# A change to a kernel

A Trainium2 kernel in raw Bass. Each change is traced through the code before it is run; then its result is given, and at the end why.

## The inputs

From the reference program:

~~~python
D_MODEL = 1024
BATCH = 1
SEQ = 256
DEPTH = 1
DEC_BATCH = 8
DEC_SEQ = 8
PAST_LEN = 2048
PAGE_SIZE = 128
GLA_HEADS = 4
GLA_DK = D_MODEL // 8
GLA_DV = D_MODEL // 4
GLA_KEY = GLA_HEADS * GLA_DK
GLA_VAL = GLA_HEADS * GLA_DV
GATE_RANK = 16
GATE_NORMALIZER = 16.0
GLA_CHUNK = 64
RMS_EPS = 1e-6
POOL_GROUPS = 4
POOL_WIDTH = D_MODEL // 2
POOL_GC = POOL_WIDTH // POOL_GROUPS
POOL_WINDOWS = (2, 4, 8, 16)
POOL_WMAX = 16
POOL_BUF = POOL_WMAX - 1
N_EXPERTS = 32
TOP_K = 4
D_FF = D_MODEL
SWIGLU_LIMIT = 7.0
GLU_ALPHA = 1.702
MOE_BLOCK = 128
LN_EPS = 1e-5
DEEPNORM_ALPHA = (2.0 * DEPTH) ** 0.25
DEEPNORM_BETA = (8.0 * DEPTH) ** -0.25
IN_SIZES = (GLA_KEY, GLA_KEY, GLA_VAL, GATE_RANK, GLA_VAL, POOL_WIDTH, D_MODEL, D_MODEL)
N_IN = sum(IN_SIZES)
kernel_name = 'gla_pool_gated_moe_deepnorm_step'
~~~

The reference program's inputs, by name, type and shape:

~~~text
x_prompt: float32 [1, 256, 1024]
x_sample: float32 [8, 8, 1024]
state_gla: float32 [1, 8, 4, 128, 256]
state_pool: float32 [1, 8, 15, 512]
w_in: float32 [1, 1024, 5648]
w_gk2: float32 [1, 16, 512]
b_gk: float32 [1, 512]
gla_norm_w: float32 [1, 256]
w_branch_gla: float32 [1, 1024, 1024]
w_pool_grp: float32 [1, 4, 128, 128]
pool_scale: float32 [1, 512]
w_branch_pool: float32 [1, 512, 1024]
b_gates: float32 [1, 2048]
w_out: float32 [1, 1024, 1024]
ln1_g: float32 [1, 1024]
ln1_b: float32 [1, 1024]
w_router: float32 [1, 1024, 32]
b_router: float32 [1, 32]
w_gu: float32 [1, 32, 1024, 2048]
b_gu: float32 [1, 32, 2048]
w_down: float32 [1, 32, 1024, 1024]
b_down: float32 [1, 32, 1024]
ln2_g: float32 [1, 1024]
ln2_b: float32 [1, 1024]
~~~

## The kernel

This version passes the check below. Parts that the changes do not touch are left out, as marked.

~~~python
from contextlib import ExitStack
import concourse.bass as bass
from concourse import mybir
D = 1024
KC = D // 128
NP, B, L = 256, 8, 8
NS = B * L
NT = NP + NS
HEADS, DK, DV = 4, 128, 256
C = 64
PBUF = 15
NE, TOPK = 32, 4
CAP = 64
# ... lines 14 to 27 left out
WIDE = 2 * UNIT
# ... lines 29 to 37 left out
UP_UNITS, DOWN_UNITS = KC // 2, KC // 4
# ... lines 39 to 132 left out
RES = 3840
# ... lines 134 to 137 left out
SLOT_T = 8376
WS = 8696
# ... lines 140 to 143 left out
MX = 14336
RT = 14344
ACTT = 14848
LISTS = ACTT
U1 = 15360
BDR = 15872
GWT = 16896
# ... lines 151 to 153 left out
SAMPLE_T = MX + 184
def build(nc, x_p, x_s, state_gla, state_pool, w_gk2, w_grp,
# ... lines 156 to 163 left out
    with ExitStack() as ctx:
        def sem(name):
            return ctx.enter_context(nc.semaphore(name))
        f32r = mybir.dt.float32r
        with nc.sbuf_tensor("under_x", [128, G], f32), nc.sbuf_tensor("x_alone", [128, KC * NT], f32) as x_alone:
            pass
        with nc.sbuf_tensor("arena_r", [128, ARENA], f32r) as ar_r, \
                nc.sbuf_tensor("ring_r", [128, MORE_AT, UNIT], f32r) as ring_r:
            pass
        ar = ctx.enter_context(nc.sbuf_tensor("arena", [128, ARENA], f32))
        ring = ctx.enter_context(nc.sbuf_tensor("ring", [128, MORE_AT, UNIT], f32))
        with nc.sbuf_tensor("alone_r", [128, WIDE], f32r) as alone_r:
            pass
        alone = ctx.enter_context(nc.sbuf_tensor("alone", [128, WIDE], f32))
# ... lines 178 to 180 left out
        ps = [ctx.enter_context(nc.psum_tensor(f"bank{i}", [128, 512], f32)) for i in range(8)]
        def reg(at, n, *dims, p=128, p0=0):
            v = ar[p0:p0 + p, at:at + n]
            if len(dims) == 1:
                v = v.rearrange("p (a b) -> p a b", a=dims[0])
            if len(dims) == 2:
                v = v.rearrange("p (a b c) -> p a b c", a=dims[0], b=dims[1])
            return v
# ... lines 189 to 207 left out
        xr = reg(VR, 3 * D, 3)
# ... lines 209 to 227 left out
        up_pad = reg(BB, 4 * (PBUF + NP), 4)
# ... lines 229 to 238 left out
        pool_out_s = ar[0:NS, SS:SS + 512]
        ln1 = (reg(KR, D), reg(BB, D))
        ln2 = (alone[:, 0:D], alone[:, D:2 * D])
        ln2_both = (alone[:, 2 * D:2 * D + 512], alone[:, 2 * D + 512:3 * D])
# ... lines 243 to 247 left out
        bdn_rows = ar[0:3 * NE, BDR:BDR + D]
        bdn_parts = ar_r[0:3 * NE, RES:RES + D]
        gw3 = reg(SLOT_T, 9 * NE, 3, 3)
        gwt = ar_r[0:3 * NE, GWT:GWT + NT]
# ... lines 252 to 255 left out
        y = reg(Y, 3 * D, 3)
        hrow = y
        h_parts = ([ar_r[:, HIGH_H + t * D:HIGH_H + (t + 1) * D] for t in range(3)],
                   [ar_r[:, at:at + D] for at in (LOW0, LOW1, LOW2)])
# ... lines 260 to 263 left out
        actt = reg(ACTT, 512, KC)
# ... lines 265 to 269 left out
        res_parts = (ar_r[:, RES:RES + D], ar_r[:, BDR:BDR + D])
        slot_t = (ar_r[:, SLOT_T:SLOT_T + NT], ar_r[:, GWT:GWT + NT])
        slot_w = reg(WS, 2)
# ... lines 273 to 281 left out
        st6 = reg(MISC, 12, 2)
        mv = reg(MISC + 12, 2)
        rstd = reg(MISC + 14, 1)
        eps_rms = reg(MISC + 16, 1)
        eps_ln = reg(MISC + 17, 1)
        idxf = reg(MISC + 22, 8)
        sm = reg(MISC + 30, 3 * TOPK, 3)
# ... lines 289 to 294 stand in the diff
        top24 = ar[0:1, LISTS + 4 * NID:LISTS + 4 * NID + RANKS]
        low = ar[0:1, LISTS + 4 * NID + RANKS:LISTS + 4 * NID + 2 * RANKS]
        filled = {i: sem(f"slot{i}_filled") for i in [*range(RING), *range(RING, MORE_AT + MORE, 2)]}
        bank_full = [sem(f"bank{i}_full") for i in range(8)]
        bank_free = [sem(f"bank{i}_free") for i in range(8)]
        x_in = [sem(f"x_in{i}") for i in range(2)]
        alone_in = sem("alone_in")
# ... lines 302 to 372 left out
        ln2_packed = sem("ln2_packed")
        last_down = sem("last_down")
        out_high = sem("out_high")
        out_ready = sem("out_ready")
        last_pieces = sem("last_pieces")
# ... lines 378 to 399 left out
        res_high = sem("res_high")
# ... lines 401 to 405 left out
        slot_ready = sem("slot_ready")
        up_used = sem("up_used")
        down_used = sem("down_used")
# ... lines 409 to 500 left out
        ex = [ps[(i + EX0) % 8] for i in range(8)]
        held = [(ex[5], ex[6]), (ex[7], ex[0])]
        both = ex[1]
# ... lines 504 to 507 left out
        def _(sp):
# ... lines 509 to 542 left out
            def wait_used(n, m=None):
# ... lines 544 to 547 left out
                sp.wait_ge(up_used if was_up else down_used, count)
# ... lines 549 to 561 left out
            for n, after in FIRST_UNITS:
                if after is not None:
                    sp.wait_ge(*full(after))
# ... lines 565 to 589 left out
            with sp.If(count > 0):
                with sp.Fori(0, count) as b:
                    e = sp.value_load(later[0:1, 1, ds(b, 1)], min_val=0, max_val=NE - 1)
                    sp.wait_ge(down_used, b * DOWN_UNITS + NE * DOWN_UNITS)
                    for j in range(EXP_UNITS):
                        load_unit(j < UP_UNITS, e, j if j < UP_UNITS else j - UP_UNITS, LATER_AT + j)
            for t, half, done, count in ((0, 0, y_final_0, 1), (1, 0, y_final, 1), (1, 1, y_final, 2), (0, 1, y_final_0, 2)):
                f0 = half * 512
                sp.wait_ge(done, count)
                sp.dma_start(y_p[0, t * 128:(t + 1) * 128, f0:f0 + 512], y[:, t, f0:f0 + 512]).then_inc(y_stored, 16)
            sp.wait_ge(y_final, 3)
            sp.dma_start(y_s.rearrange("b s d -> (b s) d")[:, 0:512], y[0:NS, 2, 0:512]).then_inc(y_stored, 16)
# ... lines 602 to 605 left out
        def _(pool):
# ... lines 607 to 640 left out
            pool.dma_start(ln1[0], ln1_g[0:1, :].broadcast_to([128, D])).then_inc(ln1_in, 16)
            pool.dma_start(ln1[1], ln1_b[0:1, :].broadcast_to([128, D])).then_inc(ln1_in, 16)
            pool.wait_ge(*full(("lg", 1)))
            pool.dma_start(lists, c_lists).then_inc(late_in, 16)
            for i in range(3):
                pool.dma_start(bdn_rows[i * NE:(i + 1) * NE, :], b_down[0, :, :]).then_inc(bdn_in, 16)
            pool.dma_start(y[NS:NS + 1, 2, :], ln2_g[0:1, :]).then_inc(ln2_in, 16)
            pool.dma_start(y[NS + 32:NS + 33, 2, :], ln2_b[0:1, :]).then_inc(ln2_in, 16)
            pool.wait_ge(ln2_kept, 4)
            for i in range(4):
                rows = slice(i % 2 * NS, (i % 2 + 1) * NS)
                nc.gpsimd.tensor_copy(ln2_both[i // 2][rows, :], ln2[i // 2][rows, i % 2 * 512:(i % 2 + 1) * 512])                    .then_inc(ln2_packed, 1)
                pool.wait_ge(ln2_packed, i + 1)
            first, second = y[:, 0, 0:512], y[:, 0, 512:]
            pool.wait_ge(whitened, 1)
            nc.gpsimd.tensor_tensor(first, first, ln2[0][:, 0:512], ALU.mult).then_inc(y_gained, 1)
            pool.wait_ge(y_gained, 1)
            nc.gpsimd.tensor_tensor(first, first, ln2[1][:, 0:512], ALU.add).then_inc(y_final_0, 1)
            pool.wait_ge(whitened, 2)
            nc.gpsimd.tensor_tensor(second, second, ln2[0][:, 512:], ALU.mult).then_inc(gained, 1)
            pool.wait_ge(stored, 16 * 2)
            pool.wait_ge(ln2_in, 32)
        @block.tensor
        def _(pe):
# ... lines 665 to 673 left out
            def weights_times(kind, i, rhs, chunks=KC, per_unit=2, between=None):
# ... lines 675 to 678 left out
                f0 = (i % per_unit) * 128
                for c in range(chunks):
                    if between is not None:
                        between(c)
                    for a, b in THREE:
                        last = mm(o[:, 0:NT], w[a][:, c, f0:f0 + 128], rhs[b][:, c, :],
# ... lines 685 to 740 left out
            def samples_times(kind, s, acts, counted=None):
                name = (kind + "s", s)
                o = claim(name)
                for c in range(KC):
                    if counted is not None:
                        pe.wait_ge(counted, c + 1)
                    for side in range(2):
                        w = unit(kind, 2 * s + side).rearrange("p (c n) -> p c n", c=KC)
                        last = mm(o[side * NS:(side + 1) * NS, 0:256], acts[c][:, NP:NT], w[:, c, :],
# ... lines 750 to 782 left out
            for h in range(HEADS):
# ... lines 784 to 806 left out
                for vc in range(2):
                    o = outs[vc]
                    f0 = h * DV + vc * 128
# ... lines 810 to 812 left out
                    for c in range(1, NP // C):
                        last = mm(o[:, c * C:(c + 1) * C], sp_st[:, h % 2, c - 1, vc * 128:(vc + 1) * 128],
                                  q[:, h, c * C:(c + 1) * C], start=False, stop=c == NP // C - 1,
                                  skip_group_check=True)
# ... lines 817 to 863 left out
            def turn_h(t, h_count):
                n = TILES[t][1]
                for half in range(2):
                    pe.wait_ge(h_ready, h_count + half)
                    o = claim(("ht", t, half))
                    for c in range(4):
                        f0 = (4 * half + c) * 128
# ... lines 871 to 891 left out
            def turn_block(j):
                pe.wait_ge(freed(("out", j, 1)), NO[("out", j, 1)] // 8 + 1)
                o = claim(("xb", j))
                for c in range(2):
                    f0 = j * 256 + c * 128
# ... lines 897 to 910 left out
            def last_rows(half):
                mm(ex[(6, 5)[half]][:, :], oh1, hrow[:, 1, half * 512:(half + 1) * 512], start=False, stop=True,
                   skip_group_check=True).then_inc(gathered, 1)
# ... lines 914 to 986 left out
            def gather_four(half):
                for c in range(4):
                    f0 = (4 * half + c) * 128
# ... lines 990 to 1002 left out
            def expert_up(where, block, gathers=None, between=(), after=(1, 3)):
                for j in range(UP_UNITS):
                    if gathers is not None and j % 2 == 0:
                        pe.wait_ge(xgt_ready, 2 * gathers - 1 + j // 2)
                    pos, landing = where(j)
                    pe.wait_ge(*landing)
                    w = slot_view(pos).rearrange("p (c n) -> p c n", c=2)
                    for c in range(2):
                        for i in range(2):
                            for side in range(2):
                                last = mm(ex[i][side * CAP:(side + 1) * CAP, :],
                                          xgt[:, 2 * j + c, block * CAP:(block + 1) * CAP],
                                          w[:, c, i * D + side * 512:i * D + (side + 1) * 512],
                                          start=j == 0 and c == 0, stop=j == UP_UNITS - 1 and c == 1)
                    last.then_inc(up_used, 1)
                    if between and j in after:
                        between[after.index(j)]()
            def turn_up(idx):
                pe.wait_ge(hg_ready, idx + 1)
                for c in range(4):
                    nc.tensor.transpose(ex[2][:, c * 128:(c + 1) * 128], hg[:, c * 128:(c + 1) * 128], ident)
                pe.wait_ge(hu_ready, idx + 1)
                for c in range(4):
                    last = nc.tensor.transpose(ex[3][:, c * 128:(c + 1) * 128], hu[:, c * 128:(c + 1) * 128], ident)
                last.then_inc(turned, 1)
            def expert_down(idx, where, between=None):
                pe.wait_ge(act_ready, idx + 1)
                for j in range(DOWN_UNITS):
# ... lines 1031 to 1033 left out
                    for c in range(4):
                        for side in range(2):
                            last = mm(ex[4][side * CAP:(side + 1) * CAP, :], actt[:, 4 * j + c, :],
                                      w[:, c, side * 512:(side + 1) * 512], start=j == 0 and c == 0,
                                      stop=j == DOWN_UNITS - 1 and c == 3)
                    last.then_inc(down_used, 1)
                    if j == 0 and between is not None:
                        between()
            def units(is_up, e, m=None):
                def where(j):
                    n = UNIT_SEQ[(is_up, e, j)]
                    return place(n), landed(n, m)
                return where
            def scatter(pair, of_quad, blocks, part):
                pe.wait_ge(res_ready, blocks)
                pe.wait_ge(slot_ready, pair + 1)
                for i in range(3 * part, 3 * part + 3):
                    t, half = i // 2, i % 2
                    t0 = (0, 128, NT - 128)[t]
                    if i >= 3:
                        pe.wait_ge(added, pair * 6 + i - 2)
                    for a in range(2):
                        last = mm(ex[5 + i % 3][:, :], slot_t[of_quad][:, t0:t0 + 128],
                                  res_parts[a][:, half * 512:(half + 1) * 512], start=a == 0, stop=a == 1)
                    last.then_inc(pieces, 1)
# ... lines 1059 to 1065 left out
            def down_bias(part):
# ... lines 1067 to 1070 left out
                for i in range(3 * part, 3 * part + 3):
                    t0 = (0, 128, NT - 128)[i // 2]
                    f0 = i % 2 * 512
                    if i >= 3:
                        pe.wait_ge(yb_used, i - 2)
                    mm(ex[5 + i % 3][:, :], gwt[:, t0:t0 + 128], bdn_parts[:, f0:f0 + 512],
                       start=True, stop=True).then_inc(yb_full, 1)
            def spread_row(i):
                p0 = NS + 32 * i
# ... lines 1080 to 1084 left out
                for half in range(2):
                    at = CONST + CST["ones"][0]
                    mm(ex[6 + half][:, :], ar[p0:p0 + 1, at:at + 128], y[p0:p0 + 1, 2, half * 512:(half + 1) * 512],
# ... lines 1088 to 1092 left out
            def down_by_columns(j):
# ... lines 1094 to 1100 left out
                for c in range(4):
                    if j == 3 and c == 2:
                        pe.wait_ge(tail_in[2], 16)
                    for side in range(2):
                        last = mm(ex[2 + half][side * CAP:(side + 1) * CAP, 0:256], g1[:, 4 * part + c, :],
                                  w[:, c, side * 256:(side + 1) * 256], start=part == 0 and c == 0, stop=part == 1 and c == 3)
                if part:
# ... lines 1108 to 1123 stand in the diff
                turn_up(e)
                expert_up(units(True, 4 * q + 1, m), 1,
                          between=[turn_weights, lambda: down_bias(0)] if first else [lambda: scatter(2 * quad - 1, 1, e, 0), lambda: scatter(2 * quad - 1, 1, e, 1)])
                if first:
                    expert_down(e, units(False, 4 * q, m), between=lambda: down_bias(1))
                    pe.wait_ge(yb_used, 6)
                    pe.wait_ge(ident_rows, 1)
# ... lines 1131 to 1134 left out
                else:
                    pe.wait_ge(added, 12 * quad - 2)
                    expert_down(e, units(False, 4 * q, m), between=lambda: turn_slots(0))
# ... lines 1138 to 1141 left out
                if first:
                    expert_up(units(True, 2), 2, gathers=2, between=[gather_rest], after=(1,))
                elif m is None:
                    expert_up(units(True, 4 * q + 2), 2, between=[lambda: spread_row(0), lambda: spread_row(1)], after=(0, 2))
                else:
                    expert_up(units(True, 4 * q + 2, m), 2)
                pe.wait_ge(res_ready, e + 1)
                pe.wait_ge(slot_ready, 2 * quad + 1)
                expert_down(e + 1, units(False, 4 * q + 1, m), between=lambda: turn_slots(1))
            def second_pair(q, m=None):
                quad = q if m is None else m + q
                e = 4 * quad + 2
                turn_up(e)
                pe.wait_ge(slot_ready, 2 * quad + 2)
                expert_up(units(True, 4 * q + 3, m), 3,
                          between=[lambda: scatter(2 * quad, 0, e, 0), lambda: scatter(2 * quad, 0, e, 1)])
                def gather_first():
                    pe.wait_ge(onehot_ready, quad + 3)
                    pe.wait_ge(added, 12 * quad + 6)
                    gather_four(0)
                expert_down(e, units(False, 4 * q + 2, m), between=gather_first)
                pe.wait_ge(xgt_ready, 2 * quad + 5)
                gather_four(1)
                turn_up(e + 1)
                expert_up(units(True, 4 * q + 4, m), 0, gathers=quad + 3)
                pe.wait_ge(res_ready, e + 1)
                expert_down(e + 1, units(False, 4 * q + 3, m))
            def final_pair():
                pair, e = NE // 2 - 1, NE - 2
# ... lines 1171 to 1177 stand in the diff
                pe.wait_ge(act_ready, e + 2)
                for j in range(3):
                    down_by_columns(j)
# ... lines 1181 to 1189 stand in the diff
            pe.wait_ge(h_ready, 6)
            last_rows(1)
            released(2)
            turn_rows(0)
            released(3)
            turn_rows(1)
            released(0)
            released(1)
            expert_up(units(True, 0), 0, gathers=1, between=[count_tokens], after=(0,))
# ... lines 1199 to 1209 left out
            with pe.If(count > 0):
                pe.sem_inc(pieces, 6)
                with pe.Fori(0, count) as loop:
# ... lines 1213 to 1217 left out
                    expert_up(lambda j: (LATER_AT + j, landed_later(LATER_AT + j, b)), 0, gathers=b + NE // 4 + 2)
                    turn_up(b + NE)
                    expert_down(b + NE, lambda j: (LATER_AT + UP_UNITS + j, landed_later(LATER_AT + UP_UNITS + j, b)))
                    scatter(b + NE // 2, 0, b + NE + 1, 0)
                    scatter(b + NE // 2, 0, b + NE + 1, 1)
# ... lines 1223 to 1225 left out
        def _(act):
# ... lines 1227 to 1232 left out
            def high_part(n, half):
                act.wait_ge(filled[n % RING], 16 * (n // RING + 1))
                raw, hi, _ = parts(n)
                A(half_of(hi, half), half_of(raw, half), ACT.Copy).then_inc(high_ready, 1)
# ... lines 1237 to 1240 left out
            for i in range(4):
                act.wait_ge(x_in[i // 2], 16)
                A(xt[0][:, 2 * i:2 * i + 2, :], x_raw[:, 2 * i:2 * i + 2, :], ACT.Copy).then_inc(xt_high, 1)
            high_part(0, 1)
            act.wait_ge(small_in, 16 * 3)
            A(wlr_high_part, wlr.unsqueeze(2).broadcast_to([128, KC, 4, 16]), ACT.Copy).then_inc(wlr_made, 1)
# ... lines 1247 to 1249 left out
            A(x_pair[:, :, 0:NS], xt[0][:, :, NP:NT], ACT.Copy).then_inc(x_pair_high, 1)
            for i in range(4):
                act.wait_ge(*full(("k", i)))
                A(k[:, i, :], bank(("k", i))[:, 0:NT], ACT.Copy).then_inc(freed(("k", i)), 1)
                high_after(("k", i))
            act.wait_ge(*full(("lr",)))
            A(lrt, bank(("lr",))[0:32, 0:NT], ACT.Copy).then_inc(lr_ready, 1)
            act.wait_ge(lr_ready, 1)
            act.sem_inc(freed(("lr",)), 1)
            for i in range(4):
                act.wait_ge(*full(("q", i)))
                A(q[:, i, :], bank(("q", i))[:, 0:NT], ACT.Copy, scale=float(DK) ** -0.5)\
# ... lines 1262 to 1265 left out
            link(A(ee[:, :, :], ee[:, :, :], ACT.Exp, scale=-1.0))
# ... lines 1267 to 1269 left out
            def keep_v(j):
                for t, (t0, n) in enumerate(TILES):
                    act.wait_ge(*full(("v", j, t)))
                    A(v[0:n, t, j * 256:(j + 1) * 256], bank(("v", j, t))[128 - n:, 0:256], ACT.Copy)\
# ... lines 1274 to 1277 left out
            A(qe[:, :, :], bb[:, :, :], ACT.Exp, scale=1.0 / 16).then_inc(exp_ready, 1)
            A(ke[:, :, :], bb[:, :, :], ACT.Exp, scale=-1.0 / 16).then_inc(exp_ready, 1)
            A(eb[:, :, :], ee[:, :, :], ACT.Exp, scale=1.0 / 16).then_inc(exp_ready, 1)
            A(bl[:, :, :], bl[:, :, :], ACT.Exp, scale=1.0 / 16).then_inc(exp_ready, 1)
            for j in range(1, 4):
                keep_v(j)
            for t, (t0, n) in enumerate(TILES):
                act.wait_ge(*full(("kt", t)))
                A(klt[:, t, :] if t < 2 else klt_s[0:NS, :], bank(("kt", t))[0:n, :], ACT.Copy).then_inc(klt_ready, 1)
# ... lines 1287 to 1292 left out
            for h in range(HEADS):
# ... lines 1294 to 1304 left out
                for vc in range(2):
                    act.wait_ge(*full(("o", h, vc)))
                    A(sq[:, vc, :], bank(("o", h, vc))[:, 0:NT], ACT.Square).then_inc(sq_ready, 1)
                    A(ot[:, 2 * h + vc, :], bank(("o", h, vc))[:, 0:NT], ACT.Copy).then_inc(freed(("o", h, vc)), 1)
# ... lines 1309 to 1316 left out
                A(rms, bank(("rms", h))[:, 0:NT], ACT.Sqrt, bias=eps_rms, scale=1.0 / DV)\
# ... lines 1318 to 1321 left out
            for half in range(2):
                A(o_parts[0][:, 4 * half:4 * half + 4, :], ot[:, 4 * half:4 * half + 4, :], ACT.Copy).then_inc(o_high, 1)
            act.wait_ge(pads_zero, 1)
            for i in range(4):
                act.wait_ge(*full(("u", i)))
                A(up_pad[:, i, PBUF:], bank(("u", i))[:, 0:NP], ACT.Copy)
                A(us_pad[:, i, :, PBUF:], bank(("u", i))[:, NP:NT].rearrange("p (b s) -> p b s", s=L), ACT.Copy)\
# ... lines 1329 to 1335 left out
            for name, dst, n in ((("up",), pool_out_p, PBUF), (("us",), pool_out_s, NS)):
                act.wait_ge(*full(name))
                A(dst, bank(name)[0:n, :], ACT.Copy).then_inc(pool_out_ready, 1)
# ... lines 1339 to 1348 left out
            for g in range(4):
                act.wait_ge(*full(("grp", g)))
                A(pg[0][:, g, :], bank(("grp", g))[:, 0:NT], ACT.Copy, scale=cols[:, 22 + g:23 + g])\
# ... lines 1352 to 1356 left out
            def turned_h(t):
                t0, n = TILES[t]
                for half in range(2):
                    act.wait_ge(*full(("ht", t, half)))
                    A(ot[:, 4 * half:4 * half + 4, t0:t0 + n],
                      bank(("ht", t, half))[:, 0:4 * n].rearrange("p (c n) -> p c n", n=n), ACT.Copy)\
# ... lines 1363 to 1371 left out
            for j in range(4):
                act.wait_ge(*full(("xb", j)))
                A(ot[:, 2 * j:2 * j + 2, 128:256], bank(("xb", j))[:, 0:256].rearrange("p (c n) -> p c n", n=128), ACT.Copy)\
# ... lines 1375 to 1379 left out
            def keep_pair(pair, count):
                s0 = pair * 128
                for half in range(2):
                    act.wait_ge(gathered, 2 * count - 1 + half)
                    A(xgt[:, 4 * half:4 * half + 4, s0:s0 + 128], ex[6 + half][:, :].rearrange("p (c s) -> p c s", s=128),
                      ACT.Copy).then_inc(xgt_ready, 1)
            def keep_half(pair, half, count):
                s0 = pair * 128
                act.wait_ge(gathered, 2 * count - 1 + half)
                A(xgt[:, 4 * half:4 * half + 4, s0:s0 + 128], ex[6 + half][:, :].rearrange("p (c s) -> p c s", s=128),
                  ACT.Copy).then_inc(xgt_ready, 1)
            def keep_four(half, count):
                act.wait_ge(gathered, 2 * count - 1 + half)
                for i in range(2):
                    c0 = 4 * half + 2 * i
                    last = A(xgt[:, c0:c0 + 2, :], ex[6 + i][:, :].rearrange("p (c s) -> p c s", s=256), ACT.Copy)
                last.then_inc(xgt_ready, 1)
            def keep_slots(pair, count, experts, last=False):
                act.wait_ge(slots_turned, count)
                for half, e in enumerate(experts):
                    p0 = half * CAP
                    A(slot_w[p0:p0 + CAP, pair:pair + 1], ex[5][p0:p0 + CAP, ds(NT + e, 1)], ACT.Copy)
                if last:
                    act.wait_ge(sides_zero, 1)
                    A(sample_t[:, NS:2 * NS], ex[5][:, NP:NT], ACT.Copy)
                A(slot_t[pair], ex[5][:, 0:NT], ACT.Copy).then_inc(slot_ready, 1)
            def keep_gate(idx):
                if not (isinstance(idx, int) and idx == 0):
                    act.wait_ge(act_ready, idx)
                act.wait_ge(up_used, (idx + 1) * UP_UNITS)
                A(hg, ex[0][:, :], ACT.Copy).then_inc(hg_ready, 1)
            def swish(idx):
                act.wait_ge(gate_ready, idx + 1)
                A(sg[:, :, :], g1[:, :, :], ACT.Sigmoid, scale=GLU_ALPHA).then_inc(swish_ready, 1)
            def keep_output(idx, pair, half, count):
                act.wait_ge(slot_ready, count)
                act.wait_ge(down_used, (idx + 1) * DOWN_UNITS)
                p0 = half * CAP
                for side in range(2):
                    last = A(res_parts[0][p0:p0 + CAP, side * 512:(side + 1) * 512],
                             ex[4][side * CAP:(side + 1) * CAP, :], ACT.Copy, scale=slot_w[p0:p0 + CAP, pair:pair + 1])
                last.then_inc(res_high, 1)
            def quad_of_blocks(quad, first=False, last=False):
                e = quad * 4
# ... lines 1424 to 1429 left out
                keep_slots(0, quad * 2 + 1, (e, e + 1))
                keep_output(e, 0, 0, quad * 2 + 1)
                if not first:
                    swish(e + 1)
                if last:
                    for i in range(4):
                        act.wait_ge(ln2_spread, i + 1)
                        A(alone[:, i * 512:(i + 1) * 512], ex[6 + i % 2][:, :], ACT.Copy).then_inc(ln2_kept, 1)
                keep_gate(e + 2)
                keep_slots(1, quad * 2 + 2, (e + 2, e + 3), last)
                keep_output(e + 1, 0, 1, quad * 2 + 1)
                swish(e + 2)
                keep_gate(e + 3)
                if last:
                    act.wait_ge(added, 6 * (NE // 2 - 1))
                    for i, (out, n, t, half) in enumerate(HELD):
                        if i == 3:
                            act.wait_ge(hg_ready, NE)
                        elif i == 4:
# ... lines 1449 to 1462 stand in the diff
                    keep_four(1, quad + 3)
                    swish(e + 3)
                    keep_gate(e + 4)
                    keep_output(e + 3, 1, 1, quad * 2 + 2)
            for i, t in enumerate(ORDER):
                n = TILES[t][1]
# ... lines 1469 to 1471 left out
            A(xg_rows[:, 0:4, :], ex[6][:, :].rearrange("p (c n) -> p c n", n=128), ACT.Copy).then_inc(rows_kept[0], 1)
            for half in range(2):
                act.wait_ge(rows_turned, half + 1)
                A(xgt[:, 4 * half:4 * half + 4, 0:128], ex[2 + half][:, :].rearrange("p (c s) -> p c s", s=128),
                  ACT.Copy).then_inc(xgt_ready, 1)
            act.wait_ge(bdn_in, 48)
            A(bdn_parts, bdn_rows, ACT.Copy).then_inc(bdn_made, 1)
            keep_gate(0)
            quad_of_blocks(0, first=True)
            with act.Fori(1, NE // 4 - 1) as quad:
                quad_of_blocks(act.snap(quad))
            quad_of_blocks(NE // 4 - 1, last=True)
# ... lines 1484 to 1490 stand in the diff
                    e = act.value_load(later[0:1, 1, ds(b, 1)], min_val=0, max_val=NE - 1)
                    keep_pair(0, b + NE // 4 + 2)
                    keep_slots(0, b + NE // 2 + 1, (e,))
                    keep_gate(b + NE)
                    swish(b + NE)
                    keep_output(b + NE, 0, 0, b + NE // 2 + 1)
            for t in range(3):
# ... lines 1498 to 1502 left out
                for half in range(2):
                    A(y[:, 0, half * 512:(half + 1) * 512], held[0][half][:, :], ACT.Identity,
                      scale=rstd2[:, 0:1], bias=shift).then_inc(whitened, 1)
            act.wait_ge(y_final, 3)
            act.dma_start(y_s.rearrange("b s d -> (b s) d")[:, 512:], y[NS:, 2, 0:512]).then_inc(y_stored, 16)
        @block.vector
        def _(dve):
# ... lines 1510 to 1515 left out
            def low_part(n, half):
                dve.wait_ge(high_ready, 2 * n + half)
                raw, hi, lo = parts(n)
                V.tensor_tensor(half_of(lo, half), half_of(raw, half), half_of(hi, half), ALU.subtract)\
# ... lines 1520 to 1526 left out
            for i in range(4):
                dve.wait_ge(xt_high, i + 1)
                V.tensor_tensor(xt[1][:, 2 * i:2 * i + 2, :], x_raw[:, 2 * i:2 * i + 2, :], xt[0][:, 2 * i:2 * i + 2, :],
                                ALU.subtract).then_inc(xt_ready, 1)
            low_part(0, 1)
            dve.wait_ge(wlr_made, 1)
            V.tensor_tensor(wlr_low_part, wlr.unsqueeze(2).broadcast_to([128, KC, 4, 16]), wlr_high_part, ALU.subtract)\
# ... lines 1534 to 1537 left out
            V.tensor_copy(x_pair[:, :, NS:], xt[1][:, :, NP:NT]).then_inc(x_pair_low, 1)
# ... lines 1539 to 1554 left out
            link(V.scalar_tensor_tensor(bb[:, :, :], bb[:, :, :], 0.0, ee[:, :, :], ALU.min, ALU.subtract))
            dve.wait_ge(starts_in, 16)
            link(V.tensor_tensor_scan(reg(EE, HEADS * NT), starts, reg(BB, HEADS * NT), 0.0, ALU.mult, ALU.add))
            for t, n in ((0, C), (1, L)):
                cum, dif, rest = by_chunk(ee, t), by_chunk(bb, t), by_chunk(bl, t)
                shape = list(cum.shape)
                V.tensor_tensor(dif, cum, cum[:, :, :, n // 2:n // 2 + 1].broadcast_to(shape), ALU.subtract)
                last = V.tensor_tensor(rest, cum[:, :, :, n - 1:n].broadcast_to(shape), cum, ALU.subtract)
            last.then_inc(diff_ready, 1)
            def both_halves(j):
                dve.wait_ge(v_half, j + 1)
                part = v[0:NS, 2, j * 256:(j + 1) * 256]
                V.tensor_tensor(part, bank(("v", j, 2))[0:NS, 0:256], part, ALU.add).then_inc(freed(("v", j, 2)), 1)
# ... lines 1568 to 1594 left out
            V.tensor_tensor(klt_s[NS:, :], bank(("kt", 2))[0:NS, :], klt_s[0:NS, :], ALU.subtract).then_inc(kls_ready, 1)
# ... lines 1596 to 1658 left out
            for half in range(2):
                dve.wait_ge(o_high, half + 1)
                V.tensor_tensor(o_parts[1][:, 4 * half:4 * half + 4, :], ot[:, 4 * half:4 * half + 4, :],
                                o_parts[0][:, 4 * half:4 * half + 4, :], ALU.subtract).then_inc(o_split, 1)
# ... lines 1663 to 1684 left out
            for g in range(4):
# ... lines 1686 to 1700 left out
                V.scalar_tensor_tensor(po[:, g, NP:NT].rearrange("p (b s) -> p b s", s=L), cs[:, :, PBUF:], w,
                                       us_pad[:, g, :, PBUF:], ALU.mult, ALU.subtract).then_inc(po_ready, 1)
# ... lines 1703 to 1706 left out
            for g in range(4):
                dve.wait_ge(*full(("grp", g)))
                dve.wait_ge(pg_high, g + 1)
                V.scalar_tensor_tensor(pg[1][:, g, :], bank(("grp", g))[:, 0:NT], cols[:, 22 + g:23 + g], pg[0][:, g, :],
                                       ALU.mult, ALU.subtract).then_inc(pg_ready, 1)
# ... lines 1712 to 1728 left out
            def scaled(dst, n, scale, bias, done):
                for half in range(2):
                    d = dst[:, half * 512:(half + 1) * 512]
                    V.scalar_tensor_tensor(d, d, scale, bias[0:n, half * 512:(half + 1) * 512],
                                           ALU.mult, ALU.add).then_inc(done, 1)
# ... lines 1734 to 1789 left out
            for s in range(2):
                dve.wait_ge(*full(("outs", s)))
                for side in range(2):
                    j = 2 * s + side
                    part = xr[0:NS, 2, j * 256:(j + 1) * 256]
                    last = V.scalar_tensor_tensor(part, part, ALPHA, bank(("outs", s))[side * NS:(side + 1) * NS, 0:256],
# ... lines 1796 to 1798 left out
                stats(xr[0:NS, 2, :], NS, s)
            link(centred(xr[0:NS, 2, :], hrow[0:NS, 2, :], NS, 1, ln1[0], rstd[0:NS]))
            scaled(hrow[0:NS, 2, :], NS, rstd[0:NS], ln1[1], h_ready)
# ... lines 1802 to 1807 left out
            for t in range(2):
                for j in range(4):
# ... lines 1810 to 1818 left out
                    if j == 0:
                        V.memset(msk[NS:, 2, :], 0.0).then_inc(mask_ready, 1)
# ... lines 1821 to 1833 left out
            V.scalar_tensor_tensor(hrow[:, 1, 0:512], xr[:, 1, 0:512], mv[:, 0:1], ln1[0][:, 0:512], ALU.subtract, ALU.mult)
# ... lines 1835 to 1837 left out
            link(V.scalar_tensor_tensor(hrow[:, 1, 512:], xr[:, 1, 512:], mv[:, 0:1], ln1[0][:, 512:], ALU.subtract, ALU.mult))
# ... lines 1839 to 1841 left out
            for e in range(2):
                last = V.tensor_scalar(oh1[:, e * CAP:(e + 1) * CAP], cst("iota64"), rank[:, 1, e:e + 1], None, ALU.is_equal)
# ... lines 1844 to 1848 left out
            for e in range(2):
                last = V.tensor_scalar(onehot[:, 0, 1, e * CAP:(e + 1) * CAP], cst("iota64"), rank[:, 1, e:e + 1], None,
                                       ALU.is_equal)
            last.then_inc(onehot_ready, 1)
            def make_onehot(col, pair):
                out = onehot[:, pair, :, :].rearrange("p t (h s) -> p t h s", h=2)
                return V.tensor_tensor(out, cst("iota64").unsqueeze(1).unsqueeze(1).broadcast_to([128, 3, 2, CAP]),
                                       rank[:, :, ds(col, 2)].unsqueeze(3).broadcast_to([128, 3, 2, CAP]), ALU.is_equal)
            def make_later(col):
                return V.tensor_tensor(onehot[:, 0, :, 0:CAP], cst("iota64").unsqueeze(1).broadcast_to([128, 3, CAP]),
                                       rank[:, :, ds(col, 1)].broadcast_to([128, 3, CAP]), ALU.is_equal)
            def keep_up(idx):
                if not (isinstance(idx, int) and idx == 0):
                    dve.wait_ge(act_ready, idx)
                dve.wait_ge(up_used, (idx + 1) * UP_UNITS)
                V.tensor_copy(hu, ex[1][:, :]).then_inc(hu_ready, 1)
            def gated(idx, e, base, out=actt):
                dve.wait_ge(turned, idx + 1)
                for i, dst in ((0, g1), (1, u1)):
                    bias = bgu[:, 8 * i:8 * i + 8, ds(e, 1)].rearrange("p (h c) a -> p h c a", h=2)
                    V.tensor_tensor(dst.rearrange("p (h c) s -> p h c s", h=2),
                                    ex[2 + i][:, :].rearrange("p (c h s) -> p h c s", h=2, s=CAP),
                                    bias.broadcast_to([128, 2, 4, CAP]), ALU.add).then_inc(blk, 1)
# ... lines 1872 to 1876 left out
                dve.wait_ge(gate_ready, idx + 1)
                V.scalar_tensor_tensor(u1[:, :, :], u1[:, :, :], 1.0, g1[:, :, :], ALU.add, ALU.mult).then_inc(blk, 1)
                dve.wait_ge(blk, base + 4)
                dve.wait_ge(swish_ready, idx + 1)
                V.tensor_tensor(out[:, :, :], u1[:, :, :], sg[:, :, :], ALU.mult).then_inc(act_ready, 1)
            def add_pieces(pair, part):
                for i in range(3 * part, 3 * part + 3):
                    t, half = i // 2, i % 2
                    n = TILES[t][1]
# ... lines 1886 to 1895 stand in the diff
                                                  ALU.mult, ALU.subtract)
                last.then_inc(res_ready, 1)
            def keep_weights():
                dve.wait_ge(*full(("gwt",)))
                link(V.tensor_copy(gwt, bank(("gwt",))[0:3 * NE, 0:NT]))
                V.tensor_tensor(gwt[2 * NE:, :], bank(("gwt",))[2 * NE:3 * NE, 0:NT], gwt[2 * NE:, :], ALU.subtract)\
                    .then_inc(gwt_ready, 1)
                dve.wait_ge(gwt_ready, 1)
                dve.sem_inc(freed(("gwt",)), 1)
            def start_output():
                for i in range(6):
                    t, f0 = i // 2, i % 2 * 512
                    n = TILES[t][1]
                    dve.wait_ge(yb_full, i + 1)
                    V.scalar_tensor_tensor(y[0:n, t, f0:f0 + 512], hrow[0:n, t, f0:f0 + 512], ALPHA,
                                           ex[5 + i % 3][128 - n:, :], ALU.mult, ALU.add).then_inc(yb_used, 1)
            def first_stats():
                for t in range(2):
                    dve.wait_ge(last_pieces, t + 1)
                    V.bn_stats(st_last[:, t, 0, :], held[t][0][:, :])
            def quad_of_blocks(quad, first=False, last=False):
                e = quad * 4
# ... lines 1918 to 1920 left out
                else:
                    add_pieces(quad * 2 - 1, 0)
                keep_up(e + 1)
                if first:
                    start_output()
                    gated(e + 1, e + 1, e * 4 + 4)
                    low_output(e, 0, 0)
                else:
                    add_pieces(quad * 2 - 1, 1)
                    low_output(e, 0, 0)
                    gated(e + 1, e + 1, e * 4 + 4)
                keep_up(e + 2)
                low_output(e + 1, 0, 1)
                gated(e + 2, e + 2, e * 4 + 8)
                if not last:
                    dve.wait_ge(slots_turned, quad * 2 + 2)
                    make_onehot(e + 4, 0)
                    make_onehot(e + 6, 1).then_inc(onehot_ready, 1)
                add_pieces(quad * 2, 0)
                keep_up(e + 3)
                add_pieces(quad * 2, 1)
                if not last:
# ... lines 1943 to 1959 stand in the diff
            dve.wait_ge(gathered, 2)
            V.tensor_copy(xg_rows[:, 4:8, :], ex[5][:, :].rearrange("p (c n) -> p c n", n=128)).then_inc(rows_kept[1], 1)
            for p in range(1, PASSES):
                last = V.tensor_scalar(rank[:, :, p * NE:(p + 1) * NE], rank[:, :, 0:NE], -float(CAP * p), None, ALU.add)
            link(last)
            split_h(2, 1)
            dve.wait_ge(soft4, 3)
# ... lines 1967 to 1988 left out
            for part in gw_parts:
                last = V.memset(part[NS:, 2, :].bitcast(f32), 0.0)
            last.then_inc(gw_step, 1)
            dve.wait_ge(gw_step, 1)
            for t, (t0, n) in enumerate(TILES):
                last = V.tensor_tensor(gw_parts[1][0:n, t, :], gw[0:n, t, :], gw_parts[0][0:n, t, :], ALU.subtract)
            last.then_inc(gw_step, 1)
            dve.wait_ge(bdn_made, 1)
            V.tensor_tensor(bdn_parts[NE:2 * NE, :], bdn_rows[NE:2 * NE, :], bdn_parts[NE:2 * NE, :], ALU.subtract)\
# ... lines 1998 to 2017 left out
            V.memset(sample_t.bitcast(f32), 0.0).then_inc(sides_zero, 1)
            keep_up(0)
            quad_of_blocks(0, first=True)
            with dve.Fori(1, NE // 4 - 1) as quad:
                quad_of_blocks(dve.snap(quad))
            quad_of_blocks(NE // 4 - 1, last=True)
            count = dve.value_load(n_later[0:1, 0:1], min_val=0, max_val=RANKS)
            with dve.If(count > 0):
                dve.wait_ge(slots_turned, NE // 2)
                dve.wait_ge(last_pieces, 5)
# ... lines 2028 to 2030 left out
                V.memset(onehot[:, 0, :, CAP:].bitcast(f32), 0.0)
                for part in res_parts:
                    V.memset(part[CAP:, :].bitcast(f32), 0.0)
                with dve.Fori(0, count) as loop:
# ... lines 2035 to 2041 left out
                    low_output(b + NE, 0, 0)
                    add_pieces(b + NE // 2, 0)
                    add_pieces(b + NE // 2, 1)
                V.memset(res_parts[1][CAP:, 0:8].bitcast(f32), 0.0).then_inc(later_done, 1)
                dve.wait_ge(held_again, 1)
                first_stats()
            for t in range(2):
                dve.wait_ge(last_pieces, 3 + t)
                link(V.bn_stats(st_last[:, t, 1, :], held[t][1][:, :]))
# ... lines 2051 to 2056 left out
            dve.wait_ge(last_pieces, 5)
# ... lines 2058 to 2061 left out
            def over(t, half):
                f0 = half * 512
                src, gain = (held[t][half], ln2[0][:, f0:f0 + 512]) if t < 2 else (both, ln2_both[0])
                return V.scalar_tensor_tensor(y[:, t, f0:f0 + 512], src[:, :], mv_last[:, t, 0:1], gain, ALU.subtract, ALU.mult)
            def finished(t, half):
                f0 = half * 512
                V.scalar_tensor_tensor(y[:, t, f0:f0 + 512], y[:, t, f0:f0 + 512], rstd2[:, t:t + 1],
                                       ln2[1][:, f0:f0 + 512] if t < 2 else ln2_both[1], ALU.mult, ALU.add).then_inc(y_final, 1)
            dve.wait_ge(ln2_packed, 4)
# ... lines 2071 to 2085 left out
def laid_out(given):
# ... lines 2087 to 2093 left out
    units = []
# ... lines 2095 to 2132 left out
~~~

## The check

Each version is built for the chip and then run in the instruction-level simulator with its race detector on. The run must end, and the outputs must be finite and agree with the reference within bounds. A version can fail by a data race, a semaphore race, a deadlock, NaN or inf, wrong values, a read of memory that it has not written, or a refusal by the build. The simulator fills memory that was never written with NaN and refuses most reads of bytes that still belong to an earlier tile.

## Change 1, to the kernel above

~~~diff
--- before.py
+++ after.py
@@ -289,6 +289,9 @@
         rsum = reg(MISC + 42, 3)
         rstd2 = reg(MISC + 45, 3)
         sample_t = ar_r[:, SAMPLE_T:SAMPLE_T + 3 * NS]
+        res_full = reg(RES, D)
+        slot_t_full = reg(GWT, NT)
+        sample_t_full = reg(SAMPLE_T, 3 * NS)
         st_last = reg(MX + 128, 36, 3, 2)
         mv_last = reg(MX + 164, 6, 3)
         shift = reg(MX + 170, 1)
@@ -1108,16 +1111,23 @@
                     last.then_inc(last_down, 1)
                     pe.wait_ge(last_down, half + 1)
                     pe.sem_inc(down_used, 1)
-            def last_scatter(half):
+            def scatter_first_half():
                 for a, done in ((0, out_high), (1, out_ready)):
-                    pe.wait_ge(done, 2 * half + 2)
+                    pe.wait_ge(done, 2)
                     for t in range(3):
-                        bank_t = held[t][half] if t < 2 else both
-                        w = slot_t[1][:, t * 128:(t + 1) * 128] if t < 2 else sample_t[:, (1 - half) * NS:(1 - half) * NS + 128]
-                        last = mm(bank_t[:, :], w, res_parts[a][:, half * 512:(half + 1) * 512],
-                                  start=False, stop=a == 1, skip_group_check=True)
-                        if a == 1 and (t < 2 or half == 1):
+                        bank_t = held[t][0] if t < 2 else both
+                        w = slot_t[1][:, t * 128:(t + 1) * 128] if t < 2 else sample_t[:, NS:NS + 128]
+                        last = mm(bank_t[:, :], w, res_parts[a][:, 0:512], start=False, stop=a == 1, skip_group_check=True)
+                        if a == 1 and t < 2:
                             last.then_inc(last_pieces, 1)
+            def scatter_second_half():
+                pe.wait_ge(out_high, 3)
+                pe.wait_ge(out_ready, 3)
+                for t in range(3):
+                    bank_t = held[t][1] if t < 2 else both
+                    w = slot_t_full[:, t * 128:(t + 1) * 128] if t < 2 else sample_t_full[:, 0:128]
+                    mm(bank_t[:, :], w, res_full[:, 512:], start=False, stop=True, skip_group_check=True)\
+                        .then_inc(last_pieces, 1)
             def first_pair(q, m=None, first=False):
                 quad = q if m is None else m + q
                 e = 4 * quad
@@ -1171,7 +1181,7 @@
                 turn_up(e)
                 pe.wait_ge(slot_ready, pair + 1)
                 pe.wait_ge(ln2_kept, 4)
-                expert_up(units(True, e + 1), 3, between=[lambda: scatter(pair - 1, 0, e, 0), lambda: scatter(pair - 1, 0, e, 1)], after=(1, 2))
+                expert_up(units(True, e + 1), 3, between=[lambda: scatter(pair - 1, 0, e, 0), lambda: scatter(pair - 1, 0, e, 1)], after=(0, 1))
                 pe.wait_ge(act_ready, e + 1)
                 turn_up(e + 1)
                 expert_down(e, units(False, e))
@@ -1181,9 +1191,9 @@
                 pe.wait_ge(res_ready, e + 1)
                 pe.wait_ge(seeded, 6)
                 pe.wait_ge(sides_zero, 1)
-                last_scatter(0)
+                scatter_first_half()
                 down_by_columns(3)
-                last_scatter(1)
+                scatter_second_half()
             pe.wait_ge(oh1_ready, 1)
             pe.wait_ge(h_ready, 5)
             last_rows(0)
@@ -1449,14 +1459,18 @@
                             act.wait_ge(hu_ready, NE)
                         A(out, y[0:n, t, half * 512:(half + 1) * 512], ACT.Copy).then_inc(seeded, 1)
                     swish(e + 3)
-                    keep_output(e + 2, 1, 0, quad * 2 + 2)
+                    act.wait_ge(slot_ready, quad * 2 + 2)
+                    act.wait_ge(down_used, (e + 3) * DOWN_UNITS)
+                    A(res_parts[0][0:CAP, 0:512], ex[4][0:CAP, :], ACT.Copy, scale=slot_w[0:CAP, 1:2])
+                    A(res_full[0:CAP, 512:], ex[4][CAP:, :], ACT.Copy, scale=slot_w[0:CAP, 1:2]).then_inc(res_high, 1)
                     A(rstd, eps_ln, ACT.Sqrt)
-                    for half in range(2):
-                        act.wait_ge(last_down, half + 1)
-                        for side in range(2):
-                            f0 = half * 512 + side * 256
-                            A(res_parts[0][CAP:, f0:f0 + 256], ex[2 + half][side * CAP:(side + 1) * CAP, 0:256],
-                              ACT.Copy, scale=slot_w[CAP:, 1:2]).then_inc(out_high, 1)
+                    act.wait_ge(last_down, 1)
+                    for side in range(2):
+                        f0 = side * 256
+                        A(res_parts[0][CAP:, f0:f0 + 256], ex[2][side * CAP:(side + 1) * CAP, 0:256],
+                          ACT.Copy, scale=slot_w[CAP:, 1:2]).then_inc(out_high, 1)
+                    act.wait_ge(last_down, 2)
+                    A(res_full[CAP:, 512:768], ex[3][0:CAP, 0:256], ACT.Copy, scale=slot_w[CAP:, 1:2]).then_inc(out_high, 1)
                 else:
                     keep_four(0, quad + 3)
                     keep_output(e + 2, 1, 0, quad * 2 + 2)
@@ -1484,7 +1498,7 @@
             act.wait_ge(lists_ready, 1)
             count = act.value_load(n_later[0:1, 0:1], min_val=0, max_val=RANKS)
             with act.If(count > 0):
-                act.wait_ge(out_ready, 4)
+                act.wait_ge(out_ready, 3)
                 act.sem_inc(res_high, 1)
                 with act.Fori(0, count) as loop:
                     b = act.snap(loop)
@@ -1886,10 +1900,10 @@
                     dve.wait_ge(pieces, pair * 6 + i + 1)
                     piece = y[0:n, t, half * 512:(half + 1) * 512]
                     V.tensor_tensor(piece, piece, ex[5 + i % 3][128 - n:, :], ALU.add).then_inc(added, 1)
-            def low_output(idx, pair, half):
+            def low_output(idx, pair, half, sides=2):
                 dve.wait_ge(res_high, idx + 1)
                 p0 = half * CAP
-                for side in range(2):
+                for side in range(sides):
                     f0 = side * 512
                     last = V.scalar_tensor_tensor(res_parts[1][p0:p0 + CAP, f0:f0 + 512], ex[4][side * CAP:(side + 1) * CAP, :],
                                                   slot_w[p0:p0 + CAP, pair:pair + 1], res_parts[0][p0:p0 + CAP, f0:f0 + 512],
@@ -1943,17 +1957,17 @@
                     low_output(e + 2, 1, 0)
                 gated(e + 3, e + 3, e * 4 + 12, out=g1 if last else actt)
                 if last:
-                    low_output(e + 2, 1, 0)
-                    for half in range(2):
-                        for side in range(2):
-                            f0 = half * 512 + side * 256
-                            dve.wait_ge(out_high, 2 * half + side + 1)
-                            V.scalar_tensor_tensor(res_parts[1][CAP:, f0:f0 + 256],
-                                                   ex[2 + half][side * CAP:(side + 1) * CAP, 0:256],
-                                                   slot_w[CAP:, 1:2], res_parts[0][CAP:, f0:f0 + 256],
-                                                   ALU.mult, ALU.subtract).then_inc(out_ready, 1)
-                        if half == 0:
-                            first_stats()
+                    low_output(e + 2, 1, 0, sides=1)
+                    for side in range(2):
+                        f0 = side * 256
+                        dve.wait_ge(out_high, side + 1)
+                        V.scalar_tensor_tensor(res_parts[1][CAP:, f0:f0 + 256], ex[2][side * CAP:(side + 1) * CAP, 0:256],
+                                               slot_w[CAP:, 1:2], res_parts[0][CAP:, f0:f0 + 256],
+                                               ALU.mult, ALU.subtract).then_inc(out_ready, 1)
+                    first_stats()
+                    dve.wait_ge(last_down, 2)
+                    V.tensor_scalar(res_full[CAP:, 768:], ex[3][CAP:, 0:256], slot_w[CAP:, 1:2], None, ALU.mult)\
+                        .then_inc(out_ready, 1)
                 else:
                     keep_up(e + 4)
                     low_output(e + 3, 1, 1)
~~~

### Trace

1. Hunks in order.
 - Names: `res_full` (RES, 1024), `slot_t_full` (GWT, 320) and `sample_t_full` (SAMPLE_T, 192) are float32 views of bytes that `ar_r` views already cover.
 - `last_scatter` is split. The first half keeps the two float32r passes. The second waits `out_high` 3 and `out_ready` 3, then issues one float32 matmul per t.
 - `final_pair`: the scatter callbacks move from `after=(1, 2)` to `(0, 1)`, and the calls are renamed.
 - ACT, last quad: the expert 30 output goes to `res_parts[0][0:CAP, 0:512]` and `res_full[0:CAP, 512:]`. Expert 31 gives two pieces of `ex[2]`, then one of `ex[3]`.
 - ACT later path: `out_ready` 4 becomes 3.
 - DVE: `low_output` gains `sides`. The last quad does side 0 only, two `ex[2]` subtractions, `first_stats`, then a `tensor_scalar` from `ex[3][CAP:]`.

2. Views. `reg` with no dims returns a 2-D slice of `ar`. SAMPLE_T is 14520, and 192 columns end at 14712, below ACTT 14848. RES+1024 = 4864. GWT+320 = 17216, the same bytes as `slot_t[1]`. No new space is taken.

3. Do the scatter operands keep their shape and meaning? Old half 0 used `sample_t[:, NS:NS+128]`, and the new first half does too. Old half 1 used columns 0:128, and the new one uses `sample_t_full[:, 0:128]`. The samples sit at columns 64:128, written by `A(sample_t[:, NS:2 * NS], ...)`, with zeros on both sides from the memset. Half 0 therefore lands them on rows 0:64 of `both` and half 1 on rows 64:128, as before. `slot_t_full[:, t*128:...]` reaches column 256 of 320.

4. Is the float32 matmul legal? Both operands are float32, output is 512 fp32 columns in one bank, K = 128. `spread_row` already passes float32 operands 512 wide. The stationary bytes were written as float32r, holding one-hot values from `keep_slots`, so a float32 read gives the same numbers. The Trainium skill's PSUM page says a matmul without `first_mm` adds where the bit is set; the old half-1 matmuls used `start=False` on the same banks, rows and columns, so the bit state needed is the same, and one full-precision product replaces high plus low.

5. Who writes all of `res_full[:, 512:]` before PE reads it?
 - Rows 0:64: ACT, `A(res_full[0:CAP, 512:], ex[4][CAP:, :], ...)`. The side-1 output of expert 30 is in `ex[4][64:]`, so the columns are right.
 - Rows 64:128, columns 512:768: ACT from `ex[3][0:CAP, 0:256]`, third `out_high`.
 - Rows 64:128, columns 768:1024: DVE from `ex[3][CAP:, 0:256]`, third `out_ready`. `down_by_columns` places `side * 256` at rows `side * CAP`, so 512+256 = 768 matches.
 ACT is strict FIFO and the row 0:64 write precedes the third `out_high`, itself incremented by an ACT engine instruction. PE waits for both counts at 3. All 512 columns by 128 rows are covered.

6. Is the low half still needed? Its columns 512: for pair 15 are no longer written, and the second half no longer reads `res_parts[1]`. The first half reads only 0:512: rows 0:64 from `low_output(..., sides=1)`, rows 64: from the two subtractions. With `sides=1` the loop still sets `last`, so `res_ready` reaches 31 and `pe.wait_ge(res_ready, e + 1)` with e = 30 passes.

7. Counts. `out_high`: 1, 2, then 3. `out_ready`: 1, 2, then 3. The first half waits 2 and 2. `last_pieces`: first half t=0,1 gives 2; second half gives 3, 4, 5. DVE waits 1, 2 in `first_stats`, then 3, 4, 5. `res_high` gets one increment for expert 30, as `keep_output` gave. ACT's later path waits `out_ready` 3, which is now the final value, before `sem_inc(res_high, 1)` makes 32; DVE's wait for 31 comes earlier in DVE order than that `out_ready`.

8. Do the waits form a cycle? PE first half needs `out_high` 2 and `out_ready` 2, which need `last_down` 1, given in j=1. DVE then blocks in `first_stats` on `last_pieces` 1 and 2, from that half. PE goes on to `down_by_columns(3)`, raising `last_down` to 2, which releases ACT and DVE. No cycle.

9. Bank conflicts. ACT reads `ex[3]` rows 0:64 while DVE may read rows 64:128, both after `last_down` 2. The Trainium skill's PSUM page keeps engines apart per bank and quadrant; quadrants 0,1 and 2,3 are disjoint. On `ex[4]`, ACT reads both halves before `res_high` 31, and DVE reads rows 0:64 after it. `first_stats` reads `ex[5]` and `ex[7]`, while the second half writes `ex[6]`, `ex[0]` and `ex[1]`. PE's write of `ex[3]` overlaps only reads of other banks.

10. DVE now writes into RES, previously only ACT's during blocks. Could that overwrite a live read? Columns 768: rows 64: were last read by PE in `scatter(14, ...)`, earlier on PE than `last_down` 2, and by DVE's own `low_output(29)`. ACT's previous write there preceded `res_high` 30. ACT's own overwrites follow `down_used` 31*DOWN_UNITS, which PE reaches after that scatter and its wait on `res_ready` 30. Concurrent first-half reads are of columns 0:512. Closed.

11. Operands. `V.tensor_scalar` has one PSUM input, a `[64,1]` scalar from partition 64 and a float32 SBUF output from partition 64. The ACT copy crosses from partitions 0:64 to 64:128 with `slot_w[CAP:]`, the same form as the existing `ex[2]` side 0. `slot_w` column 1 is written by ACT before `res_high` 31, which DVE has waited for.

12. The earlier scatter. After j=0, part 0 needs `res_ready` 30 and `slot_ready` 15. `low_output(29)` follows `keep_up(30)` on DVE and depends on `expert_down(29)`, already issued; `slot_ready` 16 was awaited. After j=1, part 1 needs `added` 85 to 87 from `add_pieces(14, 0)`, which precedes `keep_up(31)` on DVE and follows `gated(30)`, fed by `turn_up(30)` issued before this `expert_up`. Nothing there needs expert 31. Banks 6 and 7 were freed of the spread rows by `ln2_kept` 4, while `expert_up` uses 0 and 1. Seeding still waits `added` 90.

13. Later experts, if any. `keep_output` rewrites rows 0:64 as float32r across all columns, behind PE's later `down_used`. DVE's zeroing of rows 64: waits `last_pieces` 5, hence after the `res_full` reads. After these two rewrites the float32 bytes are never read as float32r, and `low_output` there uses the default two sides. The lines around 2028 are left out, but no printed final count has changed except those of `out_high` and `out_ready`, and ACT's wait on `out_ready` was adapted.

14. Weighing. No fault was found. The riskiest new access is PE's single read of `res_full[:, 512:]`, with writers on two engines; `pe.wait_ge(out_high, 3)` and `pe.wait_ge(out_ready, 3)` close it. What remains is a builder rule on mixed float32 and float32r views, or a left-out wait on `out_ready` 4. The forecast is a pass.

Verdict before the run: it passes the check (chance of passing: 86 in 100).

### Result

The version read memory that it had not written, or went out of bounds.

~~~text
RuntimeError: Attempt to read data for sbuf tensor arena (id: 10) accessed memory that's potentially conflicting with
  - arena_r (line 170, 
~~~

## Why change 1 failed

Another version passed the same check. Against the failing version (the hunks that bear on the fault; 3 others are left out):

~~~diff
--- before.py
+++ after.py
@@ -289,9 +289,9 @@
         rsum = reg(MISC + 42, 3)
         rstd2 = reg(MISC + 45, 3)
         sample_t = ar_r[:, SAMPLE_T:SAMPLE_T + 3 * NS]
-        res_full = reg(RES, D)
-        slot_t_full = reg(GWT, NT)
-        sample_t_full = reg(SAMPLE_T, 3 * NS)
+        res_full = reg(ACTT, 512)
+        slot_t_full = alone[:, 3 * D:3 * D + NT]
+        sample_t_full = alone[:, 3 * D + NT:3 * D + NT + 3 * NS]
         st_last = reg(MX + 128, 36, 3, 2)
         mv_last = reg(MX + 164, 6, 3)
         shift = reg(MX + 170, 1)
@@ -654,6 +654,8 @@
                 rows = slice(i % 2 * NS, (i % 2 + 1) * NS)
                 nc.gpsimd.tensor_copy(ln2_both[i // 2][rows, :], ln2[i // 2][rows, i % 2 * 512:(i % 2 + 1) * 512])                    .then_inc(ln2_packed, 1)
                 pool.wait_ge(ln2_packed, i + 1)
+            nc.gpsimd.memset(sample_t_full[:, 0:NS], 0.0)
+            nc.gpsimd.memset(sample_t_full[:, 2 * NS:], 0.0).then_inc(ln2_packed, 1)
             first, second = y[:, 0, 0:512], y[:, 0, 512:]
             pool.wait_ge(whitened, 1)
             nc.gpsimd.tensor_tensor(first, first, ln2[0][:, 0:512], ALU.mult).then_inc(y_gained, 1)
@@ -1123,10 +1125,11 @@
             def scatter_second_half():
                 pe.wait_ge(out_high, 3)
                 pe.wait_ge(out_ready, 3)
+                pe.wait_ge(ln2_packed, 5)
                 for t in range(3):
                     bank_t = held[t][1] if t < 2 else both
                     w = slot_t_full[:, t * 128:(t + 1) * 128] if t < 2 else sample_t_full[:, 0:128]
-                    mm(bank_t[:, :], w, res_full[:, 512:], start=False, stop=True, skip_group_check=True)\
+                    mm(bank_t[:, :], w, res_full, start=False, stop=True, skip_group_check=True)\
                         .then_inc(last_pieces, 1)
             def first_pair(q, m=None, first=False):
                 quad = q if m is None else m + q
@@ -1412,6 +1415,8 @@
                 if last:
                     act.wait_ge(sides_zero, 1)
                     A(sample_t[:, NS:2 * NS], ex[5][:, NP:NT], ACT.Copy)
+                    A(sample_t_full[:, NS:2 * NS], ex[5][:, NP:NT], ACT.Copy)
+                    A(slot_t_full, ex[5][:, 0:NT], ACT.Copy)
                 A(slot_t[pair], ex[5][:, 0:NT], ACT.Copy).then_inc(slot_ready, 1)
             def keep_gate(idx):
                 if not (isinstance(idx, int) and idx == 0):
~~~

The message says that a read through `arena` met bytes that `arena_r` still holds. The rule comes from the message and the stated check: for most reads, bytes must be read through the tensor that last wrote them, even where both tensors cover the same address.

The change reads `slot_t_full = reg(GWT, NT)` and `sample_t_full = reg(SAMPLE_T, 3 * NS)`, both slices of `ar`. In the printed lines their last writes all go through `ar_r`: `A(slot_t[pair], ...)`, `A(sample_t[:, NS:2 * NS], ...)` and `V.memset(sample_t.bitcast(f32), 0.0)`. The first matmul of `scatter_second_half` takes `slot_t_full[:, 0:128]` as weights, so that is the likely failing read; the message does not print it. `res_full[:, 512:]` was last written through `arena` and fits the rule.

In the passing kernel, `last_scatter` read `slot_t[1]` and `sample_t` through `ar_r`, the writer's name.

The repair places both operands in `alone`, fills them with two ACT copies and two Pool memsets, and adds `pe.wait_ge(ln2_packed, 5)`. Reader and writers then share a name, which satisfies the checker's rule. The repair also moves `res_full` from RES, whose bytes `res_parts` covers through `ar_r`, to ACTT. All three operands moved at once, so the passing run does not by itself show which of them the simulator refused.

Only the checker objects, as far as the code shows. Both names cover the same bytes, `slot_ready` and `sides_zero` order the writes before PE, and the values are zeros and ones. No chip run was made.

The trace in hindsight. Step 5 asked who writes the bytes, but only for `res_full[:, 512:]`, the one operand written through `arena`. The two weight operands never got that question by name.

Steps 2 to 4 passed over them. Step 2 called `slot_t_full` "the same bytes as `slot_t[1]`". Step 4 noted that the bytes "were written as float32r" and closed with "a float32 read gives the same numbers". That settles the value, not the checker's ownership. Step 14 then named mixed views as a leftover risk of the builder, although the simulator's rule on bytes of an earlier tile is part of the check.

The printed lines suffice: `slot_t` and `sample_t` are slices of `ar_r`, `reg` slices `ar`, and no printed line writes GWT or SAMPLE_T through `ar` after `keep_slots`. Steps 6 to 12 on counts, banks and ordering stand.

To carry over. When a change adds a second view over bytes of another SBUF tensor, list for every operand, stationary ones included, the tensor name of its last writer. Equal address and equal values do not satisfy this simulator.
